# A change to a kernel

A Trainium2 kernel in raw Bass. Each change is traced through the code before it is run; then its result is given, and at the end why.

## The inputs

From the reference program:

~~~python
D_MODEL = 1024
BATCH = 1
SEQ = 512
DEPTH = 1
HEAD_DIM = 64
A_HEADS = 6
A_BRANCHES = ((128, 1), (512, 4), (2048, 16))
B_HEADS = 4
B_KEY_DIM = 32
B_VAL_DIM = 64
B_GATE_RANK = 16
B_GATE_TAU = 16.0
B_CHUNK = 16
C_HEADS = 6
C_BLOCK = 256
C_TOPK = 3
C_QCHUNK = 16
REL_BUCKETS = 32
REL_MAX_DIST = 2048
D_FF = 4 * D_MODEL
EPS = 1e-6
NEG_INF = -1e30
A_WIDTH = A_HEADS * HEAD_DIM
B_QK = B_HEADS * B_KEY_DIM
B_WIDTH = B_HEADS * B_VAL_DIM
C_WIDTH = C_HEADS * HEAD_DIM
MIX_WIDTH = A_WIDTH + B_WIDTH + C_WIDTH
IN_SIZES = (A_WIDTH, A_WIDTH, A_WIDTH, B_QK, B_QK, B_WIDTH, B_WIDTH, B_GATE_RANK, C_WIDTH, C_WIDTH, C_WIDTH)
IN_WIDTH = sum(IN_SIZES)
DEPTH_2 = 2
GRID_W = 64
CTX_LEN = 256
MLA_HEADS = 8
QK_NOPE = 64
QK_ROPE = 32
V_HEAD = 64
Q_LORA = 384
KV_LORA = 256
AXIS_ROPE = QK_ROPE // 2
ROPE_BASE = 10000.0
Q_BLOCK = 128
FNET_GROUPS = 4
FNET_GROUP_W = 64
FNET_W = FNET_GROUPS * FNET_GROUP_W
HYENA_W = 256
HYENA_CONV = 3
FILTER_EMB = 33
FILTER_ORDER = 64
OFF_Q = 0
def setup_inputs(seed=0):
    out = dict(first_inputs(seed))
    for name, value in second_inputs(seed + 1).items():
        if name != "x":
            out[name + "_2"] = value
    return out
def setup_inputs(seed=0):
    import zlib
    import numpy as np
    out = dict(_drawn_inputs(seed))
    spreads = {}
    factors = {'norm1_w': 3.53,
     'gla_b_a': 3.81,
     'gla_norm_w': 8.0,
     'norm2_w': 3.112,
     'final_norm_w': 2.7,
     'ctx_2': 4.752,
     'norm1_g_2': 3.416,
     'q_norm_g_2': 8.0,
     'kv_norm_g_2': 8.0,
     'hy_conv_b_2': 8.0,
     'hy_b1_2': 7.602,
     'hy_freq_2': 8.0,
     'hy_b2_2': 5.654,
     'norm2_g_2': 4.334}
    for name, (base, spread) in spreads.items():
        noise = np.random.default_rng([zlib.crc32(name.encode()), seed]).standard_normal(out[name].shape)
        drawn = base * np.exp(spread * noise) if base else spread * noise
        out[name] = __import__('jax').numpy.asarray(drawn.astype(out[name].dtype))
    for name, factor in factors.items():
        out[name] = (out[name] * factor).astype(out[name].dtype)
    return out
~~~

## The kernel

This version passes the check below. Parts that the changes do not touch are left out, as marked.

~~~python
import math
from contextlib import ExitStack
import numpy as np
import concourse.bass as bass
from concourse import mybir
F32 = mybir.dt.float32
F32R = mybir.dt.float32r
ALU = mybir.AluOpType
ACT = mybir.ActivationFunctionType
AX = mybir.AxisListType
P = 128
D = 1024
KT = D // P
S = 512
SC = 256
T2 = S + SC
DH = 64
EPS = 1e-6
A_HEADS = 6
B_HEADS, B_DK, B_DV, B_RANK, B_CHUNK, B_TAU = 4, 32, 64, 16, 16, 16.0
C_HEADS = 6
NCHUNK = S // B_CHUNK
# ... lines 23 to 26 left out
NOPE, ROPE = 64, 32
# ... lines 28 to 36 left out
STRIP = 640
def rel_bucket(n):
    n = np.maximum(n, 0)
    exact = REL_BUCKETS // 2
    logv = (np.log(np.maximum(n, 1).astype(np.float32) / exact) / np.float32(math.log(REL_MAX / exact)))
    large = np.minimum(exact + (logv * (REL_BUCKETS - exact)).astype(np.int32), REL_BUCKETS - 1)
    return np.where(n < exact, n, large)
def shape_constants():
    f64 = np.float64
    c = {}
    c["ident"] = np.eye(P)
    c["row"] = np.tile(np.arange(11) == 5, (P, 1)).astype(f64)
# ... lines 49 to 55 stand in the diff
    c["bucket_of"][:REL_BUCKETS] = np.arange(REL_BUCKETS)[:, None] == rel_bucket(dist)[None, :]
    times = (dist <= 128) * 1.0 + (dist % 4 == 0) + (dist % 16 == 0)
    log_a = np.where((dist >= 0) & (times > 0), np.log(np.maximum(times, 1)), NEG)
    c["log_reach"] = np.zeros((P, STRIP))
    c["log_reach"][:A_HEADS] = log_a
    c["log_reach"][A_HEADS:A_HEADS + C_HEADS] = np.where(dist >= 0, 0.0, NEG)
    inv = (np.float32(10000.0) ** (-np.arange(0, 16, 2, dtype=np.float32) / 16)).astype(np.float32)
    tok = np.arange(S)
    ang = np.concatenate([(tok // 64).astype(np.float32)[:, None] * inv, (tok % 64).astype(np.float32)[:, None] * inv], 1)
    j = np.arange(ROPE)
    which = j // 16 * 8 + j % 8
    c["rope"] = np.tile(np.cos(ang)[:, which].T, (P // ROPE, 1))
    c["rope_sin"] = np.tile(np.sin(ang)[:, which].T, (P // ROPE, 1))
    first_half = np.where(np.arange(P) % 16 < 8, 1.0, -1.0)
    c["sign"] = np.stack([-first_half, first_half], 1)
    g = np.arange(P)
    same = g[:, None] // 64 == g[None, :] // 64
# ... lines 73 to 80 stand in the diff
    return np.ascontiguousarray(table.reshape(k // P, P, m).transpose(1, 0, 2).reshape(P, -1))
def sequence_tables():
    out = {}
    for L, name in ((S, "x"), (SC, "c")):
        t = np.arange(L)
# ... lines 86 to 102 left out
        ang = (np.float32(2.0 * math.pi) * t.astype(np.float32)[:, None] / np.float32(L) * fr).astype(np.float32)
# ... lines 104 to 114 left out
    flat, at = [], {}
    for k, rows in out.items():
        at[k] = (len(flat), len(rows), rows[0].shape[1])
# ... lines 118 to 123 left out
    plan, at = {}, 0
# ... lines 125 to 138 left out
        self.sems, self.counts, self.at = {}, {}, {}
# ... lines 140 to 143 left out
    def did(self, name, key):
        name, part = PART_OF.get(name, (name, None))
        key = key if part is None else (part, key)
        assert (name, key) not in self.at, (name, key)
        self.counts[name] = self.counts.get(name, 0) + 1
        self.at[name, key] = self.counts[name]
        return self.sem(name), 1
    def when(self, name, key):
        name, part = PART_OF.get(name, (name, None))
        key = key if part is None else (part, key)
        return self.sem(name), (self.known[name, key] if self.known else 1)
# ... lines 155 to 157 left out
    def did(self):
        self.total += 16
        return self.sem, 16
def build(nc, dr, out_t, plan, known):
    with ExitStack() as top:
        led = Ledger(nc, top, known)
        did, when = led.did, led.when
# ... lines 165 to 177 left out
        C = {n: keep("c_" + n, [P, CONST_W[n]]) for n in CONSTS if n not in ("bucket_of", "log_reach", "rope_sin")}
# ... lines 179 to 188 left out
        def place(name, shape, offset, dtype=F32):
            assert arena + offset + 4 * int(np.prod(shape[1:])) <= nc.sbuf_usable_end, name
            return nc.alloc_sbuf_tensor_at(name, shape, dtype, offset=arena + offset)
        HS_1 = place("normed_1", [P, 2, KT, S], 0, F32R)
        V = place("values", [P, S // P, D], 32768)
# ... lines 194 to 196 left out
        bucket_of = place("c_bucket_of", [P, STRIP], 70656)
        log_reach = place("c_log_reach", [P, STRIP], 73216)
# ... lines 199 to 201 left out
                 [again(f"att_prob_odd_{i}", [(i + 1) * P], kept, at)
                  for i, (kept, at) in enumerate((("s_fw1", 0), ("c_dft64", 0), ("s_fw3", 4 * S), ("c_rope", 0)))]]
        ST = [place("strips_0", [P, S], 86016), place("strips_1", [P, S], 88064), again("strips_2", [S], "s_fw3"), B_[:, 4, :]]
        cond_in = place("cond_in", [P, 3, 2 * KT], 86016)
        att_st = place("att_stat", [P, 8, 4], 110784)
# ... lines 207 to 214 stand in the diff
        gla["state"] = beside("state", [NCHUNK, DH], 0)
        mix_6, mix_7 = tile("mix_6", 7), tile("mix_7", 8)
        HS_T1 = place("mix_split_1", [P, 2, KT, S], 0, F32R)
        G1 = place("hidden_1", [P, 2, 2 * GROUP, S], 32768, F32R)
        act_tmp_1 = place("hidden_tmp_1", [P, 2, S], 65536)
# ... lines 220 to 238 left out
        VH = place("v_heads", [P, 2, MH * 2 * DH], 73760, F32R)
# ... lines 240 to 259 left out
        psum = top.enter_context(nc.psum_tensor("psum", [P, 8, 512], F32))
# ... lines 261 to 268 left out
        def bank(b, w=512, n=1):
            if n == 1:
                return psum[:, b, 0:w]
            return psum[:, b:b + 2, :].rearrange("p b w -> p (b w)")[:, 0:w]
# ... lines 273 to 279 left out
        bank_of = {}
# ... lines 281 to 314 left out
        MOD_LATE = [(t, half) for half in range(2) for t in range(48)]
# ... lines 316 to 326 left out
        def in1_kept(i, b):
            dst, src = in1_home(i), psum[:, b, :]
            if i not in [q for q, _ in PAIRS]:
                return dst, src
            dst, src = (x.rearrange("p (b c) -> p b c", c=P) for x in (dst, src))
            return dst[:, :, ::-1], src
# ... lines 333 to 338 left out
            return IN1[BEFORE + u] if BEFORE + u < len(IN1) else None
        GATE, VT, PAIR, KTOK, U_AT, CARRY, GATES, ROOTS = 4, 14, 18, 50, 53, 81, (105, 113), 102
        SPLIT_MIX = {113: 0, 114: 1, 115: 2, 116: 5, 117: 6, 118: 3, 119: 4}
        OUT_ORDER, OUT_CUTS = [0, 1, 2, 5, 6, 3, 4, 7], (2, 4, 6, 7)
        def gap_step(h):
# ... lines 344 to 354 stand in the diff
            pr, r = divmod(h - CARRY - 7 - n, 8)
            return pr if r == 0 and 0 <= pr < 2 else None
        def prob_columns(u, i):
            x = att_pt[u % 2]
            if i == 0:
                return x[:, 0:P].unsqueeze(1)[:, :, ::-1]
# ... lines 361 to 453 left out
        def tensor_program(pe):
# ... lines 455 to 528 left out
            def product_as_made(tag, tiles, x, ranges, x_ready, evac, bs, at, order=range(KT), places=None, ends=True):
                for k in range(KT + 1):
                    if k < KT:
                        pe.wait_ge(*when(*x_ready(k)[0]))
                    for parts, kk in ((((0, 0), (1, 0)), k), (((0, 1),), k - 1)):
# ... lines 534 to 537 left out
                        for (i, _), b, load in zip(tiles, bs, at):
# ... lines 539 to 543 left out
                            for part_w, part_x in parts:
                                for r, (lo, hi) in enumerate(ranges):
                                    to, c = (r, 0) if places is None else places[r]
# ... lines 547 to 645 left out
            def project_values(half, banks):
                for t in range(4):
                    bank_of["v1", half, t] = banks[t]
                for s in range(4):
                    j = split_at[use_load("w_v1", (half, s), split=True)]
                    pe.wait_ge(*when(lo_of(j), j))
                    for jj in range(2):
# ... lines 653 to 659 left out
                        if jj:
                            m.then_inc(*did("gemm", ("v1", half, s)))
# ... lines 662 to 665 left out
            def linear_at(h):
                def home(step):
                    b = bank_of["gla", step] = take(1, "gla")
                    wait_bank(b)
                    return b
                if h == GATE:
                    b = home("gate")
                    pe.wait_ge(*when(*in1_keep(16)))
                    m = pe.matmul(bank(b), small["w_a2"][0:B_RANK, :], B_[0:B_RANK, 4, :], start=True, stop=True)
                    m.then_inc(*did("gla_pe", "gate"))
                    freed[b] = [("gla_vec", "z")]
                if h in (VT, VT + 2):
                    f = (h - VT) // 2
                    b = home(("vt", f))
                    for t in range(4):
                        pe.wait_ge(*when("in1_vec" if t % 2 else "in1_act", ("v", 0, t)))
                        m = pe.transpose(psum[:, b, t * P:(t + 1) * P], V[:, t, f * P:(f + 1) * P], C["ident"][:, :])
                    m.then_inc(*did("gla_pe", ("vt", f)))
                    freed[b] = [("gla_vec" if f else "gla_act", ("vt", f))]
                if PAIR <= h < PAIR + 2 * B_CHUNK:
                    s, pr = divmod(h - PAIR, 2)
                    n = NCHUNK * (B_CHUNK - s)
                    b = home(("pairs", s, pr))
                    pe.wait_ge(*when("gla_pool", ("qk_decay", s)))
                    m = pe.matmul(bank(b, n), C["spread"][64 * pr:64 * pr + 64, :], gla["decays"][64 * pr:64 * pr + 64, s % 2, 0:n],
                                  start=True, stop=True)
                    m.then_inc(*did("gla_pe", ("pairs", s, pr)))
                    freed[b] = [("gla_vec", ("times_v", s, pr))]
                if h == KTOK:
                    b = home("ktok")
                    pe.wait_ge(*when("gla_pool", "k_end"))
                    for t in range(4):
                        m = pe.transpose(psum[:, b, t * P:(t + 1) * P], gla["kt"][:, t * P:(t + 1) * P], C["ident"][:, :])
                    m.then_inc(*did("gla_pe", "ktok"))
                    freed[b] = [("gla_act", "ktok")]
                if u_step(h) is not None:
                    i = u_step(h)
# ... lines 703 to 715 stand in the diff
                    if part + pr == 0:
                        pe.wait_ge(*when("gla_vec", ("state", NCHUNK - 1)))
                        pe.wait_ge(*when("gla_pool", "q_in"))
                    for n in range(max(1, 4 * part), 4 * part + 4):
                        for hd in (2 * pr, 2 * pr + 1):
                            r0 = 64 * (hd % 2)
                            m = pe.matmul(psum[r0:r0 + DH, b, n * B_CHUNK:(n + 1) * B_CHUNK], gla["state"][32 * hd:32 * hd + 32, n - 1, :],
                                          gla["eb"][32 * hd:32 * hd + 32, n * B_CHUNK:(n + 1) * B_CHUNK], start=True, stop=True)
                    if part == 7:
                        m.then_inc(*did("gla_pe", ("carried", pr)))
                        freed[b] = [("gla_vec", ("whole", pr))]
                if carry_after(h, 4) is not None:
                    pr = carry_after(h, 4)
                    b = home(("mean", pr))
                    pe.wait_ge(*when("gla_vec", ("square", pr)))
                    m = pe.matmul(bank(b), C["mean64"][:, :], gla["vT"][:, pr, :], start=True, stop=True)
                    m.then_inc(*did("gla_pe", ("mean", pr)))
                    freed[b] = [("gla_vec", ("mean", pr))]
            def logits(n):
                p, i = ATT[n][0] // 2, ATT[n][1]
                bs = [take(1, "row") for _ in range(2)]
# ... lines 737 to 740 left out
                for j, b in enumerate(bs):
                    bank_of["att", "logits", n + j] = b
                    q, keys = (QK[64 * j:64 * j + DH, p % 2, side, :] for side in range(2))
# ... lines 744 to 756 left out
            def values(p):
# ... lines 758 to 761 left out
                if p == 0:
                    for half in range(2):
                        for t in range(4):
                            pe.wait_ge(*when("in1_vec" if t % 2 else "in1_act", ("v", half, t)))
# ... lines 766 to 1308 left out
        def vector_program(ve):
# ... lines 1310 to 1351 left out
            def normed_steps(tag, HS, ranges, gain, shift, what="spread", at=0):
# ... lines 1353 to 1382 left out
                        ve.scalar_tensor_tensor(out=x[:, a:z], in0=x[:, a:z], scalar=gain(t), in1=bank(bank_of[tag, "spread"] + r, z - a),
                                                op0=ALU.mult, op1=ALU.mult).then_inc(*did(tag + "_vec", ("scaled", t, r)))
# ... lines 1385 to 1415 left out
            def late_modulation():
                yield
                for n, (t, half) in enumerate(MOD_LATE):
                    if n % 2 == 0:
                        yield
                    if t == 0:
                        ve.wait_ge(late_cond_sem, 32 * (half + 1))
# ... lines 1423 to 1442 left out
            def strips_at(h):
                if h == 3:
                    ve.wait_ge(*when("strips_pe", "rows"))
                    ve.tensor_tensor(bias_rows[0:NH, :], bank(2, STRIP, 2)[0:NH, :], log_reach[0:NH, :], ALU.add).then_inc(*did("strips_vec", "rows"))
            def linear_at(h):
                Bc, la, kt, eb, VT_, ACC, D1, E_ = (gla[n] for n in ("b", "la", "kt", "eb", "vT", "acc", "decays", "mul"))
                ST_ = gla["state"]
                Q = B_[:, 0, :]
                if h == GATE:
                    ve.wait_ge(*when("gla_pe", "gate"))
                    ve.tensor_scalar(la[:, :], bank(bank_of["gla", "gate"]), vec("gla_b"), None, ALU.add).then_inc(*did("gla_vec", "z"))
                    ve.wait_ge(*when(*in1_keep(6)))
                    ve.tensor_scalar(Q, Q, B_DK ** -0.5, None, ALU.mult).then_inc(*did("gla_vec", "q_scaled"))
                if h == GATE + 2:
                    ve.wait_ge(*when("gla_act", "softplus"))
                    ve.scalar_tensor_tensor(out=la[:, :], in0=la[:, :], scalar=0.0, in1=eb[:, :], op0=ALU.min, op1=ALU.subtract).then_inc(*did("gla_vec", "log_gate"))
                    ve.wait_ge(*when("gla_vec", "log_gate"))
                    ve.tensor_scalar(la[:, :], la[:, :], 1.0 / B_TAU, None, ALU.mult).then_inc(*did("gla_vec", "log_decay"))
                    ve.wait_ge(*when("gla_vec", "log_decay"))
                    ve.wait_ge(inputs_rest.sem, REST)
                    ve.tensor_tensor_scan(Bc[:, :], C["not_first"][:, :], la[:, :], 0.0, ALU.mult, ALU.add).then_inc(*did("gla_vec", "b"))
                if h == VT + 3:
                    ve.wait_ge(*when("gla_pe", ("vt", 1)))
                    ve.tensor_copy(VT_[:, 1, :], bank(bank_of["gla", ("vt", 1)])).then_inc(*did("gla_vec", ("vt", 1)))
                if PAIR <= h < PAIR + 2 * B_CHUNK:
                    s, pr = divmod(h - PAIR, 2)
                    w, n = B_CHUNK - s, NCHUNK * (B_CHUNK - s)
                    b = bank_of["gla", ("pairs", s, pr)]
                    ve.wait_ge(*when("gla_pe", ("pairs", s, pr)))
                    if s == 0:
                        ve.wait_ge(*when("gla_act", ("vt", 0)))
                        ve.wait_ge(*when("gla_vec", ("vt", 1)))
                        ve.tensor_tensor(ACC[:, pr, :], bank(b), VT_[:, pr, :], ALU.mult).then_inc(*did("gla_vec", ("times_v", s, pr)))
                    else:
                        ve.wait_ge(*when("gla_vec", ("add", s - 1, pr) if s > 1 else ("times_v", 0, pr)))
                        ve.tensor_tensor(cut(E_[:, pr, :], s), bank(b, n).rearrange("p (c w) -> p c w", w=w), ch(VT_[:, pr, :])[:, :, 0:w],
                                         ALU.mult).then_inc(*did("gla_vec", ("times_v", s, pr)))
                        ve.wait_ge(*when("gla_vec", ("times_v", s, pr)))
# ... lines 1481 to 1483 left out
                if s is not None:
                    j, w = s % 2, B_CHUNK - s
                    if s > 1:
                        ve.wait_ge(*when("gla_pe", ("pairs", s - 2, 1)))
                    elif s == 0:
                        ve.wait_ge(*when("gla_vec", "b"))
                        ve.wait_ge(*when("n1_pool", ("lo", KT - 1, 0)))
                        ve.wait_ge(*when("n1_vec", ("lo", KT - 2, 0)))
# ... lines 1492 to 1500 stand in the diff
                            continue
                        if n == 1:
                            ve.wait_ge(*when("gla_act", "decay"))
                        ve.wait_ge(*when("gla_vec", ("state", n - 1)))
                        ve.scalar_tensor_tensor(out=ST_[:, n, :], in0=ST_[:, n - 1, :], scalar=gla["dec"][:, n:n + 1], in1=u, op0=ALU.mult,
                                                op1=ALU.add).then_inc(*did("gla_vec", ("state", n)))
                if carry_after(h, 1) is not None:
                    pr = carry_after(h, 1)
                    ve.wait_ge(*when("gla_pe", ("carried", pr)))
                    ve.wait_ge(*when("gla_vec", ("add", B_CHUNK - 1, pr)))
                    ve.tensor_tensor(ACC[:, pr, B_CHUNK:], psum[:, bank_of["gla", ("carried", pr)], B_CHUNK:], ACC[:, pr, B_CHUNK:], ALU.add).then_inc(*did("gla_vec", ("whole", pr)))
                    ve.wait_ge(*when("gla_vec", ("whole", pr)))
                    ve.tensor_tensor(VT_[:, pr, :], ACC[:, pr, :], ACC[:, pr, :], ALU.mult).then_inc(*did("gla_vec", ("square", pr)))
                if carry_after(h, 5) is not None:
                    pr = carry_after(h, 5)
                    ve.wait_ge(*when("gla_pe", ("mean", pr)))
                    ve.tensor_scalar(VT_[:, pr, :], bank(bank_of["gla", ("mean", pr)]), EPS, None, ALU.add).then_inc(*did("gla_vec", ("mean", pr)))
                if h in (ROOTS + 2, ROOTS + 3):
                    pr = h - ROOTS - 2
                    ve.wait_ge(*when("gla_act", ("root", pr)))
                    ve.scalar_tensor_tensor(out=VT_[:, pr, :], in0=VT_[:, pr, :], scalar=vec("gla_norm", pr), in1=ACC[:, pr, :], op0=ALU.mult,
                                            op1=ALU.mult).then_inc(*did("gla_vec", ("normed", pr)))
                if h - 2 in GATES:
                    pr = GATES.index(h - 2)
                    x = (la, kt)[pr]
                    ve.wait_ge(*when("gla_pool", ("gate_one", pr)))
                    ve.reciprocal(x[:, :], x[:, :]).then_inc(*did("gla_vec", ("gate_inverse", pr)))
                if h - 4 in GATES:
                    pr = GATES.index(h - 4)
                    ve.wait_ge(*when("gla_pool", ("gate", pr)))
                    ve.wait_ge(*when("gla_vec", ("normed", pr)))
                    ve.tensor_tensor(B_[:, 2 + pr, :], (la, kt)[pr][:, :], VT_[:, pr, :], ALU.mult).then_inc(*did("gla_vec", ("mix", pr)))
# ... lines 1533 to 1552 left out
            def prob_t(n):
# ... lines 1554 to 1559 left out
                ve.tensor_copy(prob_columns(u, i), bank(bank_of["att", "turn", n], (i + 1) * P).rearrange("p (t q) -> p t q", q=P)).then_inc(*did("att_vec", ("probT", n)))
            def mix(p):
# ... lines 1562 to 1564 left out
                ve.tensor_copy(mix_1(p if p < 3 else p + 2), two(bank(bank_of["att", "values", p]))).then_inc(*did("att_vec", ("mix", p)))
# ... lines 1566 to 2036 left out
            def attention_2(l):
# ... lines 2038 to 2048 left out
                    ve.tensor_tensor(QH[64:96, h % 3, 0:S], x, C["rope"][m:m + 32, :], ALU.mult).then_inc(*did(tag + "_vec", ("q_cos", h)))
# ... lines 2050 to 2062 left out
                            ve.tensor_copy(q_turn[:, lo:hi], psum[:, bank_of[tag, "rope", p, r], 0:hi - lo]).then_inc(*did(tag + "_vec", ("rope", p, r)))
# ... lines 2064 to 2102 left out
                def mix(hv):
                    u, n0 = halves[hv]
                    h, q = units[u][0], units[u][1] + items[n0][1] * P
                    r0 = 64 * (h % 2)
# ... lines 2107 to 2148 left out
        def scalar_program(ac):
            at = [0]
            def split_hi(upto):
                while at[0] <= upto and at[0] < len(loads):
# ... lines 2153 to 2160 left out
                    ac.copy(WS[:, j % SPLIT_RING, 0, 0:w], ring_of(i, 0, w)).then_inc(*did("split_hi", j))
            def stage(name, index):
                split_hi(load_at[name, index] + AHEAD)
            def fetch(dst, src, group):
                ac.dma_start(dst, src).then_inc(*group.did())
            def square(tag, n, src, dsts, a, z, gain=1.0):
# ... lines 2167 to 2169 left out
                ac.activation(dst[:, a:z], src[:, a:z], ACT.Square, scale=gain).then_inc(*did(tag + "_act", ("square", n)))
            def root(tag, nt, n, factor=1, c=0):
                ac.wait_ge(*when(tag + "_pe", "sums"))
                ac.activation(sum_rows(nt, c), psum[0:nt, bank_of[tag, "sums"], 0:P], ACT.Sqrt, bias=vec("eps", 0 if factor == 1 else 1, nt),
                              scale=factor / n).then_inc(*did(tag + "_act", ("root", c)))
            def square_part(norm, n, p):
# ... lines 2176 to 2178 left out
                ac.activation(SQ[:, min(n, 1), a:z], X[:, n, a:z], ACT.Square, scale=1.0).then_inc(*did(square_tag(norm, n, p) + "_act", ("square", n)))
# ... lines 2180 to 2186 left out
            def root_table(n, x=None):
                ac.activation(rs[:, 0:1], vec("eps") if x is None else x, ACT.Sqrt).then_inc(*did("table_act", n))
# ... lines 2189 to 2191 left out
            def normed_steps(tag, HS, ranges, shift, at=0):
                for t in range(KT):
                    for r, (a, z) in enumerate(ranges):
                        tmp, hi = scaled_at(tag, t, a, z), HS[:, 0, t, a - at:z - at]
                        ac.wait_ge(*when(tag + "_vec", ("scaled", t, r)))
                        if shift is None:
                            ac.copy(hi, tmp).then_inc(*did(tag + "_act", ("hi", t, r)))
                            continue
                        ac.activation(hi, tmp, ACT.Identity, bias=shift(t, r), scale=1.0).then_inc(*did(tag + "_act", ("hi", t, r)))
                        if t % 2:
                            if t > 1:
                                ac.wait_ge(*when(tag + "_pool", ("lo", t - 2, r)))
                            ac.activation(SQF[:, a:z], tmp, ACT.Identity, bias=shift(t, r), scale=1.0).then_inc(*did(tag + "_act", ("whole", t, r)))
                    yield
            def linear_at(h):
                Bc, la, kt, eb, VT_, D1 = (gla[n] for n in ("b", "la", "kt", "eb", "vT", "decays"))
                if h == GATE + 1:
                    ac.wait_ge(*when("gla_vec", "z"))
                    ac.activation(eb[:, :], la[:, :], ACT.Abs).then_inc(*did("gla_act", "abs"))
                    ac.wait_ge(*when("gla_act", "abs"))
                    ac.activation(eb[:, :], eb[:, :], ACT.Exp, scale=-1.0).then_inc(*did("gla_act", "exp"))
                    ac.wait_ge(*when("gla_act", "exp"))
                    ac.activation(eb[:, :], eb[:, :], ACT.Ln, bias=1.0).then_inc(*did("gla_act", "softplus"))
                if h == GATE + 4:
                    ac.wait_ge(*when("gla_vec", "b"))
                    ac.activation(gla["dec"][:, :], ch(Bc[:, :])[:, :, B_CHUNK - 1], ACT.Exp).then_inc(*did("gla_act", "decay"))
                    ac.activation(eb[:, :], Bc[:, :], ACT.Exp).then_inc(*did("gla_act", "exp_b"))
                if h == GATE + 5:
                    ac.wait_ge(*when("gla_pool", "to_end"))
                    ac.activation(kt[:, :], kt[:, :], ACT.Exp).then_inc(*did("gla_act", "exp_to_end"))
                if h == VT + 1:
                    ac.wait_ge(*when("gla_pe", ("vt", 0)))
                    ac.copy(VT_[:, 0, :], bank(bank_of["gla", ("vt", 0)])).then_inc(*did("gla_act", ("vt", 0)))
                s = gap_step(h)
                if s is not None:
                    j, n = s % 2, NCHUNK * (B_CHUNK - s)
                    ac.wait_ge(*when("gla_vec", ("gap", s)))
# ... lines 2229 to 2235 stand in the diff
                        ac.activation(VT_[:, pr, :], VT_[:, pr, :], ACT.Ln).then_inc(*did("gla_act", ("log", pr)))
                    for pr in range(2):
                        ac.wait_ge(*when("gla_act", ("log", pr)))
                        ac.activation(VT_[:, pr, :], VT_[:, pr, :], ACT.Exp, scale=-0.5).then_inc(*did("gla_act", ("root", pr)))
                if h in GATES:
# ... lines 2241 to 2247 stand in the diff
                    ac.wait_ge(*when("gla_vec", ("mix", t - 3)))
                else:
                    p = t if t < 3 else t - 2
                    ac.wait_ge(*when("att_act" if p % 2 else "att_vec", ("mix", p)))
                if t == 0:
                    ac.wait_ge(*when("gemm", ("in1", IN1[-1])))
                ac.copy(two(HS_T1[:, 0, t, :]), mix_1(t)).then_inc(*did("mix1_act", ("hi", t)))
            def exps(n):
# ... lines 2256 to 2258 left out
                ac.activation(x[:, :], x[:, :], ACT.Exp, bias=att_st[:, n % 8, 0:1], scale=1.0,
                              accum_out=att_st[:, n % 8, 1:2]).then_inc(*did("att_act", ("exp", n)))
            def prob(n):
# ... lines 2262 to 2264 left out
                ac.activation(x[:, :], x[:, :], ACT.Identity, scale=att_st[:, n % 8, 3:4]).then_inc(*did("att_act", ("prob", n)))
            def prob_t(n):
# ... lines 2267 to 2272 left out
                ac.copy(prob_columns(u, i), bank(bank_of["att", "turn", n], (i + 1) * P).rearrange("p (t q) -> p t q", q=P)).then_inc(*did("att_act", ("probT", n)))
            def mix(p):
# ... lines 2275 to 2277 left out
                ac.copy(mix_1(p if p < 3 else p + 2), two(bank(bank_of["att", "values", p]))).then_inc(*did("att_act", ("mix", p)))
            def mixers():
# ... lines 2280 to 2297 left out
                def keep(i):
                    if IN1.index(i) % 2 == 0:
# ... lines 2300 to 2302 left out
                        ac.copy(*in1_kept(i, bank_of["in1", i])).then_inc(*did("in1_act", ("keep", i)))
# ... lines 2304 to 2308 left out
                ac.activation(cond_in[:, 1, :], cond_in[:, 0, :], ACT.Exp, scale=-1.0).then_inc(*did("cond_act", "exp"))
# ... lines 2310 to 2315 left out
                for half in range(2):
                    for s in range(4):
                        stage("w_v1", (half, s))
                        half_tick()
                        if s == 3:
                            ac.wait_ge(*when("gemm", ("v1", half, 3)))
                            for t in (0, 2):
                                ac.copy(V[:, t, half * 512:(half + 1) * 512], bank(bank_of["v1", half, t])).then_inc(*did("in1_act", ("v", half, t)))
# ... lines 2324 to 2515 left out
            def in_projection_2(l):
# ... lines 2517 to 2522 left out
                def evac(i):
                    _, kind, j = IN2[i]
                    for r, (a, z) in enumerate(in2_span(l, i)):
                        ps = psum[:, bank_of[tag, i] + r, 0:z - a]
                        if kind == "conv":
                            ac.wait_ge(*when("gemm", (tag, i)))
                            ac.activation(U[:, j, a:z], ps, ACT.Identity, bias=vecs[:, cb + j:cb + j + 1],
                                          scale=vecs[:, cw + 6 + j:cw + 7 + j]).then_inc(*did(tag + "_act", ("conv", j, r)))
# ... lines 2531 to 2614 left out
            def attention_2(l):
# ... lines 2616 to 2621 left out
                def make_pair(p):
# ... lines 2623 to 2625 left out
                    for r, (lo, hi) in enumerate(RG):
                        ac.wait_ge(*when(tag + "_pe", ("q", p, r)))
                        for h in (2 * p, 2 * p + 1):
                            if h > 2:
                                ac.wait_ge(*when(tag + "_pe", ("logits", last_logits[h - 3])))
                            half = psum[64 * (h % 2):64 * (h % 2) + 64, bank_of[tag, "q", p, r], 0:hi - lo]
# ... lines 2632 to 2693 left out
            def block_2(l):
# ... lines 2695 to 2698 left out
                else:
                    normed_split("n3", HS_2X, X1, shift)
                    ac.wait_ge(*when("n3_pe", ("final", 0)))
                    ac.copy(final_rows[:, :], bank(bank_of["n3", "final"])).then_inc(*did("n3_act", "final"))
# ... lines 2703 to 2713 left out
        def gpsimd_program(po):
# ... lines 2715 to 2730 left out
            def normed_steps(tag, HS, ranges, shift, at=0):
                for t in range(KT):
                    for r, (a, z) in enumerate(ranges if t % 2 else ()):
                        po.wait_ge(*when(tag + "_act", ("hi" if shift is None else "whole", t, r)))
# ... lines 2735 to 2753 left out
            def linear_at(h):
                Bc, la, kt, eb, D1 = (gla[n] for n in ("b", "la", "kt", "eb", "decays"))
                if h == GATE + 4:
                    last_b = ch(Bc[:, :])[:, :, B_CHUNK - 1:B_CHUNK].broadcast_to([P, NCHUNK, B_CHUNK])
                    po.wait_ge(*when("gla_vec", "b"))
                    po.tensor_tensor(ch(kt[:, :]), last_b, ch(Bc[:, :]), ALU.subtract).then_inc(*did("gla_pool", "to_end"))
                if h == GATE + 5:
                    po.wait_ge(*when("gla_act", "exp_b"))
                    po.tensor_tensor(eb[:, :], eb[:, :], B_[:, 0, :], ALU.mult).then_inc(*did("gla_pool", "q_in"))
                if h == GATE + 6:
                    po.wait_ge(*when("gla_act", "exp_to_end"))
                    po.wait_ge(*when(*in1_keep(7)))
                    po.tensor_tensor(kt[:, :], kt[:, :], B_[:, 1, :], ALU.mult).then_inc(*did("gla_pool", "k_end"))
                s = gap_step(h)
                if s is not None:
                    j, w = s % 2, B_CHUNK - s
                    x = cut(D1[:, j, :], s)
                    po.wait_ge(*when("gla_act", ("decay", s)))
# ... lines 2772 to 2787 stand in the diff
                    po.wait_ge(*when("gla_act", ("gate_exp", pr)))
                    po.tensor_scalar(x[:, :], x[:, :], 1.0, None, ALU.add).then_inc(*did("gla_pool", ("gate_one", pr)))
                if h - 3 in GATES:
                    pr = GATES.index(h - 3)
                    x = (la, kt)[pr]
                    po.wait_ge(*when("gla_vec", ("gate_inverse", pr)))
                    po.tensor_tensor(x[:, :], x[:, :], B_[:, 2 + pr, :], ALU.mult).then_inc(*did("gla_pool", ("gate", pr)))
# ... lines 2795 to 2798 left out
            def mixers():
# ... lines 2800 to 2815 left out
                for half in range(2):
# ... lines 2817 to 2915 left out
            def attention_2(l):
# ... lines 2917 to 2927 left out
                if l == 0:
                    po.memset(QH[96:128, :, S:T2], 0.0).then_inc(*did(tag + "_pool", "no_turn"))
                    for h in range(MH):
                        m = 32 * (h % 4)
                        po.wait_ge(*when(tag + "_pool", ("q_context", h - 1) if h else "no_turn"))
                        po.wait_ge(*when(tag + "_vec", ("rope", h // 4 * 2, 1)))
# ... lines 2934 to 2965 left out
        def sync_program(sy):
            at = [0]
            def fill(upto):
                while at[0] <= upto and at[0] < len(loads):
# ... lines 2970 to 2978 left out
                    src = dr[name][index % 1000] if name == "tables" else dr[name][index[0]] if name == "w_uv" else dr[name][index]
                    sy.dma_start(ring_of(i, 0, w), src if w == SLOT else src[:, 0:w]).then_inc(ring_sem[i % RING], 16)
# ... lines 2981 to 2987 left out
                sy.dma_start(X[:, 2 * i:2 * i + 2, 0:S], dr["x_t"][:, 2 * i:2 * i + 2, :]).then_inc(x_sem[i], 16)
            fill(2)
            sy.dma_start(cond_in[:, 0, :].rearrange("p (v j) -> p v j", v=2), dr["cond"].rearrange("v (p j) -> p v j", p=P)).then_inc(cond_in_sem, 16)
            for name in ("rel_bias", "w_a2"):
                sy.dma_start(small[name][0:small_rows[name], :], dr[name]).then_inc(*inputs_rest.did())
# ... lines 2993 to 2999 stand in the diff
            sy.wait_ge(rows_sem, 16)
            sy.wait_ge(cond_saved_sem, 16)
            for u in range(NH):
                strip = bass.AP(tensor=ROWS.tensor, offset=ROWS.offset + u * STRIP, ap=[[1, P], [1, S]])
                if u > 1:
                    fill(load_at["w_in1", IN1[min(BEFORE + u, len(IN1) - 1)]] + AHEAD)
                if u == 3:
                    sy.wait_ge(*when("gla_pe", "gate"))
# ... lines 3008 to 3012 left out
            for v in range(2):
                sy.dma_start(cond[:, v, :], COND[v:v + 1, :].broadcast_to([P, D])).then_inc(mod_cond, 16)
# ... lines 3015 to 3024 left out
            for n, (t, half) in enumerate(MOD_LATE):
                if n % 2 == 0:
                    fill(places[n // 2 + 1] + RING)
                if t == 0:
                    if half:
                        sy.wait_ge(*when("late_vec", ("dot", n - 1)))
                    for v in range(2):
                        sy.dma_start(late_cond[:, v, :], COND[v:v + 1, 512 * half:512 * half + 512].broadcast_to([P, 512])).then_inc(late_cond_sem, 16)
                if n > 2:
                    sy.wait_ge(*when("late_vec", ("dot", n - 3)))
                sy.dma_start(late_ring[:, n % 3, :], dr["w_mod"][1, t][:, 512 * half:512 * half + 512]).then_inc(late_sem[n % 3], 16)
# ... lines 3036 to 3107 left out
        at, n = VEC[name]
# ... lines 3109 to 3124 left out
def kernel(**inputs):
    import concourse.bacc as bacc
    from concourse.bass_utils import run_bass_kernel_spmd as run
    arrays, at = lay_out({k: np.asarray(v) for k, v in inputs.items()})
    def blank():
        nc = bacc.Bacc("TRN2", target_bir_lowering=False, num_devices=1)
        dr = {n: nc.dram_tensor("in_" + n, a.shape, F32, kind="ExternalInput").ap() for n, a in arrays.items()}
        return nc, dr, nc.dram_tensor("out_t", (P, KT, S), F32, kind="ExternalOutput").ap()
# ... lines 3133 to 3138 left out
~~~

## The check

Each version is built for the chip and then run in the instruction-level simulator with its race detector on. The run must end, and the outputs must be finite and agree with the reference within bounds. A version can fail by a data race, a semaphore race, a deadlock, NaN or inf, wrong values, a read of memory that it has not written, or a refusal by the build. The simulator fills memory that was never written with NaN and refuses most reads of bytes that still belong to an earlier tile.

## Change 1, to the kernel above

~~~diff
--- before.py
+++ after.py
@@ -49,7 +49,7 @@
     two = (np.arange(P)[:, None] // 32 % 2) == (np.arange(P)[None, :] // 64)
     c["spread"] = two.astype(f64)
     c["mean64"] = (np.arange(P)[:, None] // 64 == np.arange(P)[None, :] // 64) / 64.0
-    c["in_chunk"] = (np.arange(P)[:, None] // B_CHUNK == np.arange(P // B_CHUNK)[None, :]).astype(f64)
+    c["chunk_of"] = (np.arange(P)[:, None] // B_CHUNK % 4 == np.arange(4)[None, :]).astype(f64)
     c["not_first"] = np.tile((np.arange(S) % B_CHUNK != 0).astype(f64), (P, 1))
     dist = S - 1 - np.arange(STRIP)
     c["bucket_of"] = np.zeros((P, STRIP))
@@ -73,8 +73,8 @@
     a = 2 * np.pi * ((g[:, None] % 64) * (g[None, :] % 64) % 64) / 64
     c["dft64"] = np.concatenate([np.cos(a) * same, np.sin(a) * same], 1)
     return {k: v.astype(np.float32) for k, v in c.items()}
-CONSTS = ["ident", "row", "spread", "mean64", "in_chunk", "not_first", "bucket_of", "log_reach", "rope", "rope_sin", "sign", "dft64"]
-CONST_W = {"ident": P, "row": 11, "spread": P, "mean64": P, "in_chunk": P // B_CHUNK, "not_first": S,
+CONSTS = ["ident", "row", "spread", "mean64", "chunk_of", "not_first", "bucket_of", "log_reach", "rope", "rope_sin", "sign", "dft64"]
+CONST_W = {"ident": P, "row": 11, "spread": P, "mean64": P, "chunk_of": 4, "not_first": S,
            "bucket_of": STRIP, "log_reach": STRIP, "rope": S, "rope_sin": S, "sign": 2, "dft64": 2 * P}
 def slots_of(table):
     k, m = table.shape
@@ -207,8 +207,8 @@
         tile = lambda name, i, n=1: place("gla_" + name, [P, n, S] if n > 1 else [P, S], 92352 + 2048 * i)
         gla = {"b": place("gla_b", [P, S], 90176), "dec": place("gla_dec", [P, NCHUNK], 92224), "la": tile("la", 0), "kt": tile("kt", 1),
                "eb": tile("eb", 2), "vT": tile("vT", 3, 2), "acc": tile("acc", 5, 2)}
-        gla["ktok"] = place("gla_ktok", [P, 4, P], 92352)
-        gla["vm"] = [gla["vT"][:, 0, :], gla["vT"][:, 1, :], gla["kt"][:, :]]
+        by_tile = lambda x: x.rearrange("p (t c) -> p t c", c=P)
+        gla["ktok"] = [place("gla_ktok", [P, 4, P], 92352), by_tile(gla["kt"][:, :]), by_tile(gla["vT"][:, 0, :]), by_tile(gla["vT"][:, 1, :])]
         beside = lambda name, shape, at: nc.alloc_sbuf_tensor_at("gla_" + name, [P, *shape], F32, offset=squares_at + at)
         gla["decays"] = beside("decays", [2, S], 0)
         gla["mul"] = beside("mul", [2, S], 4096)
@@ -344,11 +344,14 @@
             s = (h - PAIR + 3) // 2
             return s if (h - PAIR) % 2 and 0 <= s < B_CHUNK else None
         def u_step(h):
-            g, r = divmod(h - U_AT, 6)
-            return 4 * g + r if 0 <= g < 4 and r < 4 else None
+            g, r = divmod(h - U_AT, 12)
+            return 8 * g + 2 * r if 0 <= g < 2 and r < 4 else None
         def u_taken(h):
-            g, r = divmod(h - U_AT, 6)
-            return g if 0 <= g < 4 and r == 4 else None
+            g, r = divmod(h - U_AT, 12)
+            return 2 * g + (r - 4) // 2 if 0 <= g < 2 and r in (4, 6) else None
+        def u_place(n):
+            t, c = divmod(n, 8)
+            return ("u", t // 2, c // 4), (t % 2 * 4 + c % 4) * DH
         def carry_step(h):
             return divmod(h - CARRY, 8) if 0 <= h - CARRY < 16 else None
         def carry_after(h, n):
@@ -703,13 +706,20 @@
                     t, hd = divmod(i, B_HEADS)
                     if i == 0:
                         pe.wait_ge(*when("gla_act", "ktok"))
-                    b = home(("u", t)) if hd == 0 else bank_of["gla", ("u", t)]
-                    pe.wait_ge(*when("gla_pool", ("vm", i)))
-                    m = pe.matmul(psum[32 * hd:32 * hd + 32, b, :], gla["ktok"][:, t, 32 * hd:32 * hd + 32], gla["vm"][i % 3],
-                                  start=True, stop=True)
+                    if i % 8 == 0:
+                        for half in range(2):
+                            home(("u", t // 2, half))
+                    for hd in (hd, hd + 1):
+                        for c in range(4):
+                            for half in range(2):
+                                d, r0 = (hd + c + 2 * half) % B_HEADS, 64 * half
+                                to, at_c = u_place(8 * t + 4 * half + c)
+                                m = pe.matmul(psum[32 * d:32 * d + 32, bank_of["gla", to], at_c:at_c + DH], gla["ktok"][c][r0:r0 + 64, t, 32 * d:32 * d + 32],
+                                              V[r0:r0 + 64, t, d * DH:(d + 1) * DH], start=True, stop=True)
                     m.then_inc(*did("gla_pe", ("u", i)))
-                    if hd == B_HEADS - 1:
-                        freed[b] = [("gla_vec", ("state", 8 * t + 7))]
+                    if i % 8 == 6:
+                        for half in range(2):
+                            freed[bank_of["gla", ("u", t // 2, half)]] = [("gla_vec", ("state", 8 * t + 7))]
                 if carry_step(h) is not None:
                     pr, part = carry_step(h)
                     b = home(("carried", pr)) if part == 0 else bank_of["gla", ("carried", pr)]
@@ -1492,9 +1502,10 @@
                     ve.tensor_tensor(cut(D1[:, j, :], s), ch(Bc[:, :])[:, :, s:], ch(Bc[:, :])[:, :, 0:w], ALU.subtract).then_inc(*did("gla_vec", ("gap", s)))
                 if u_taken(h) is not None:
                     t = u_taken(h)
-                    ve.wait_ge(*when("gla_pe", ("u", 4 * t + 3)))
+                    ve.wait_ge(*when("gla_pe", ("u", 8 * (t // 2) + 6)))
                     for n in range(8 * t, 8 * t + 8):
-                        u = psum[:, bank_of["gla", ("u", t)], n % 8 * DH:(n % 8 + 1) * DH]
+                        to, at_c = u_place(n)
+                        u = psum[:, bank_of["gla", to], at_c:at_c + DH]
                         if n == 0:
                             ve.wait_ge(*when("gla_vec", ("add", B_CHUNK - 1, 1)))
                             ve.tensor_copy(ST_[:, 0, :], u).then_inc(*did("gla_vec", ("state", 0)))
@@ -2229,7 +2240,12 @@
                     ac.activation(D1[:, j, 0:n], D1[:, j, 0:n], ACT.Exp).then_inc(*did("gla_act", ("decay", s)))
                 if h == KTOK + 1:
                     ac.wait_ge(*when("gla_pe", "ktok"))
-                    ac.copy(gla["ktok"][:, :, :].rearrange("p t c -> p (t c)"), bank(bank_of["gla", "ktok"])).then_inc(*did("gla_act", "ktok"))
+                    for c in range(4):
+                        if c == 2:
+                            ac.wait_ge(*when("gla_vec", ("times_v", B_CHUNK - 1, 1)))
+                        m = ac.activation(gla["ktok"][c][:, :, :].rearrange("p t c -> p (t c)"), bank(bank_of["gla", "ktok"]), ACT.Identity,
+                                          scale=C["chunk_of"][:, c:c + 1])
+                    m.then_inc(*did("gla_act", "ktok"))
                 if h == ROOTS:
                     for pr in range(2):
                         ac.wait_ge(*when("gla_vec", ("mean", pr)))
@@ -2241,7 +2257,7 @@
                     pr = GATES.index(h)
                     ac.wait_ge(*when(*in1_keep((8, 9)[pr])))
                     if pr == 0:
-                        ac.wait_ge(*when("gla_pe", ("u", 15)))
+                        ac.wait_ge(*when("gla_pe", ("u", 14)))
                     ac.activation((la, kt)[pr][:, :], B_[:, 2 + pr, :], ACT.Exp, scale=-1.0).then_inc(*did("gla_act", ("gate_exp", pr)))
             def split_mix_1(t):
                 if t in (3, 4):
@@ -2772,16 +2788,6 @@
                     po.tensor_tensor(x, x, ch(B_[:, 0, :])[:, :, s:], ALU.mult).then_inc(*did("gla_pool", ("q_decay", s)))
                     po.wait_ge(*when("gla_pool", ("q_decay", s)))
                     po.tensor_tensor(x, x, ch(B_[:, 1, :])[:, :, 0:w], ALU.mult).then_inc(*did("gla_pool", ("qk_decay", s)))
-                if u_step(h + 2) is not None:
-                    i = u_step(h + 2)
-                    t, hd = divmod(i, B_HEADS)
-                    if i > 2:
-                        po.wait_ge(*when("gla_pe", ("u", i - 3)))
-                    else:
-                        po.wait_ge(*when("gla_pe", "ktok") if i == 2 else when("gla_vec", ("times_v", B_CHUNK - 1, 1)))
-                    src = V[:, t, hd * DH:(hd + 1) * DH].unsqueeze(1).broadcast_to([P, P // B_CHUNK, DH])
-                    po.tensor_tensor(gla["vm"][i % 3].rearrange("p (n v) -> p n v", v=DH), src,
-                                     C["in_chunk"][:, :].unsqueeze(2).broadcast_to([P, P // B_CHUNK, DH]), ALU.mult).then_inc(*did("gla_pool", ("vm", i)))
                 if h - 1 in GATES:
                     pr = GATES.index(h - 1)
                     x = (la, kt)[pr]
@@ -2993,7 +2999,7 @@
             sy.dma_start(bucket_of[:, :], dr["c_bucket_of"]).then_inc(*inputs_strips.did())
             sy.dma_start(log_reach[:, :], dr["c_log_reach"]).then_inc(*inputs_strips.did())
             fill(4)
-            for n in ("in_chunk", "sign", "not_first", "spread", "mean64"):
+            for n in ("chunk_of", "sign", "not_first", "spread", "mean64"):
                 sy.dma_start(C[n][:, :], dr["c_" + n]).then_inc(*inputs_rest.did())
             sy.dma_start(small["fw2"][0:small_rows["fw2"], :], dr["fw2"]).then_inc(*inputs_rest.did())
             fill(load_at["w_in1", filler(1)])
~~~

### Trace

1. Hunks.
- Constants: `in_chunk` [128,8] becomes `chunk_of` [128,4], equal to 1 where `p // 16 % 4 == c`; the name lists follow.
- Placement: `gla["vm"]` goes. `gla["ktok"]` becomes four views: `gla_ktok` (92352, the bytes of `la`), `kt` (94400), `vT[:,0]` (98496), `vT[:,1]` (100544).
- Helpers: `u_step` and `u_taken` get period 12; `u_place` is new.
- TensorE: 16 matmuls per step into two banks, reading `V` directly. The wait on `("vm", i)` goes and `freed` is rewritten.
- VectorE: new wait key, `u` comes from `u_place`.
- ScalarE: four scaled Identity activations replace one copy, with one increment.
- ScalarE gate: waits on `("u", 14)`.
- GpSimd: the `vm` block goes with its waits.
- Sync: DMA name.

2. Steps and keys. `u_step`: h=53..56 gives i=0,2,4,6 and h=65..68 gives i=8,10,12,14. `u_taken`: h=57 t=0, h=59 t=1, h=69 t=2, h=71 t=3. VectorE waits on `("u", 6)` for t=0,1 and `("u", 14)` for t=2,3, and both are produced. `freed` is set at i=6 (t=1, state 15) and i=14 (t=3, state 31), the last readers of those banks. `CARRY` = 81 follows h=71. No key is duplicated or missing.

3. Values. For chunk n = 8t+4·half+c, the tokens are rows 64·half+16c..+15 of tile t. There `p // 16 % 4 == c`, so `ktok[c][r0:r0+64]` keeps only that chunk. For fixed c and half, `hd` takes four consecutive values over two steps (i=0: 0,1; i=2: 2,3), so `d` covers all four heads. `u_place(0)` = (("u",0,0), 0). `u_place(13)` = (("u",0,1), (4+1)·64 = 320). `u_place(31)` = (("u",1,1), 448), ending at 512. Writer and reader use the same function, every partition and column is written once, and every matmul has `start=True, stop=True`. `V[:, t, d*64:(d+1)*64]` is the slice the removed block read. The arithmetic matches.

4. Two row tiles into one bank? The Trainium skill, "PSUM — Partial Sum Buffer", says writes from different row tiles into one bank collide and software must separate them. Inside a step, half 0 (rows 0–63) goes to `("u", t//2, 0)` and half 1 (rows 64–127) to `("u", t//2, 1)`, because `u_place` takes `c // 4` of `4*half + c`. Each bank sees one row tile within the group. Output starts at `32*d` and both operands start at `r0`, so the tile positions are legal. VectorE reads only after the group's last matmul, and the same page says matmuls complete in program order.

5. TensorE reads of `V`. At h=14, `pe.wait_ge(... ("v", 0, t))` runs for t=0..3, and columns 0..255 lie in half 0. The reads are covered by these earlier waits on the same engine.

6. Writes of `ktok[c]` against earlier readers.
- c=0 takes the bytes the old copy took.
- c=1 overwrites `kt`, last read by the transposes; `ac.wait_ge(*when("gla_pe", "ktok"))` covers them.
- c=2,3 overwrite `vT`, read by `times_v`. The wait at c==2 on `("times_v", 15, 1)` (h=49) reaches a count above every earlier `times_v`.
- `C["chunk_of"]` arrives on `inputs_rest`. ScalarE waited on `("gla_vec", "b")` at h=8, which follows `ve.wait_ge(inputs_rest.sem, REST)`. The DMA count is unchanged.
- The activation reads PSUM fp32 with a [128,1] SBUF scale and writes SBUF, which is legal for ScalarE.

7. One increment for four activations: is the last one enough? `m.then_inc(*did("gla_act", "ktok"))` sits on c=3. The four write disjoint tiles and only read the bank, so none reads a neighbour's output. The PSUM page states that the ScalarE queue is strict FIFO and that an engine-attached increment fires on completion. TensorE's wait at i=0 and `freed[b] = [("gla_act", "ktok")]` both rest on that increment. The printed `h == GATE + 4` block gives each activation its own increment, so it is no precedent. The order rests on the FIFO statement alone and is the thinnest point so far.

8. Later writers of the four views.
- `la` at h=105 follows `("u", 14)` on ScalarE.
- `kt` at h=113 follows that same wait, earlier in the ScalarE stream.
- `vT` is next written by `square` at h=89 and 97, after `("carried", pr)`. That matmul follows every u matmul on TensorE, and it also waited on state 31.
All reads by the u matmuls precede these writes.

9. Waits removed with the GpSimd block: `("u", i-3)`, `"ktok"`, `("times_v", 15, 1)`. Did later GpSimd work in `linear_at` lean on them? `gate_one` waits on `gate_exp` and `gate` waits on `gate_inverse`. TensorE formerly learned `times_v` through `vm`; it now learns it through `"ktok"`. GpSimd's read of `V` is gone, leaving no reader to order. GpSimd's other work at these steps is left out.

10. Banks and deadlock. Each group now takes two banks through `home` at h=53 and h=65, held until VectorE finishes state 15 (h=59) and state 31 (h=71). Before, one bank was taken at h=53, 59, 65 and 71 and read four steps later. `take` and `wait_bank` are left out.
- If the two `"gla"` takes at h=53 include the `ktok` bank, `wait_bank` meets `("gla_act", "ktok")` from h=51, which has no cycle.
- At h=65 a reused bank waits on state 15, issued at h=59, which depends only on `("u", 6)`.
- No `"gla"` step takes a bank between h=53 and 65, or between 65 and 81: pairs end at 49, `ktok` is at 50, `carried` starts at 81. So `freed`, unset for those banks until i=6 and i=14, is not consulted early by printed code.
- Two successive takes return distinct banks in the printed `bs = [take(1, "row") for _ in range(2)]` usage. The `"gla"` pool size is not printed.

11. ScalarE's new wait at h=51 on `("times_v", 15, 1)` points back to h=49. That step needs `("pairs", 15, 1)`, then `qk_decay` 15 and `decay` 15 from h=45 on ScalarE. All of these are earlier, so there is no cycle.

12. One constant shrinks by four columns, and the placed tiles keep their offsets.

13. Weighing. No printed line leads to a certain fault. The riskiest new access is TensorE's read of `ktok[0..2]` under the single increment, closed by `pe.wait_ge(*when("gla_act", "ktok"))` with ScalarE's FIFO order. Next is the pair of row tiles, separated by `u_place`. The unseen bank allocator could still yield a shared bank or a stall. The forecast is a pass.

Verdict before the run: it passes the check (chance of passing: 70 in 100).

### Result

The version passed the check. It also gave the right result on a Trainium2 chip.

## Why change 1 passed

A near version failed with a data race:

~~~text
PsumBankConflict: PSUM bank conflict (core 0): PE WRITE(psum) and the earlier PE WRITE(psum) both use PSUM bank 2, partitions 32-63, and nothing orders them: the earlier instruction is PE instruction #560 and engine PE is only synchronized with PE instructions through #537. PSUM collision: two Tensor Engine matmuls from different row tiles (stationary operands at SBUF partitions 32 and 0, tiling mode 32x32) write the same PSUM bank quadrant (partitions 32-63 and 32-63) without ordering. The PE array runs different row tiles of one tiling mode concurrently; on trn2 this is NRT error 1004 (PSUM_COLLISION) at 4 or more fp32 columns per matmul and silently wrong sums at 1-2 columns.
[cut]
~~~

From that version to this one (the hunks that bear on the fault; 4 others are left out):

~~~diff
--- before.py
+++ after.py
@@ -50,5 +50,5 @@
     c["spread"] = two.astype(f64)
     c["mean64"] = (np.arange(P)[:, None] // 64 == np.arange(P)[None, :] // 64) / 64.0
-    c["chunk_side"] = (np.arange(P)[:, None] // B_CHUNK % 2 == np.arange(2)[None, :]).astype(f64)
+    c["chunk_of"] = (np.arange(P)[:, None] // B_CHUNK % 4 == np.arange(4)[None, :]).astype(f64)
     c["not_first"] = np.tile((np.arange(S) % B_CHUNK != 0).astype(f64), (P, 1))
     dist = S - 1 - np.arange(STRIP)
@@ -208,5 +208,6 @@
         gla = {"b": place("gla_b", [P, S], 90176), "dec": place("gla_dec", [P, NCHUNK], 92224), "la": tile("la", 0), "kt": tile("kt", 1),
                "eb": tile("eb", 2), "vT": tile("vT", 3, 2), "acc": tile("acc", 5, 2)}
-        gla["ktok"] = [place("gla_ktok", [P, 4, P], 92352), gla["kt"][:, :].rearrange("p (t c) -> p t c", c=P)]
+        by_tile = lambda x: x.rearrange("p (t c) -> p t c", c=P)
+        gla["ktok"] = [place("gla_ktok", [P, 4, P], 92352), by_tile(gla["kt"][:, :]), by_tile(gla["vT"][:, 0, :]), by_tile(gla["vT"][:, 1, :])]
         beside = lambda name, shape, at: nc.alloc_sbuf_tensor_at("gla_" + name, [P, *shape], F32, offset=squares_at + at)
         gla["decays"] = beside("decays", [2, S], 0)
@@ -344,9 +345,12 @@
             return s if (h - PAIR) % 2 and 0 <= s < B_CHUNK else None
         def u_step(h):
-            g, r = divmod(h - U_AT, 6)
-            return 4 * g + r if 0 <= g < 4 and r < 4 else None
+            g, r = divmod(h - U_AT, 12)
+            return 8 * g + 2 * r if 0 <= g < 2 and r < 4 else None
         def u_taken(h):
-            g, r = divmod(h - U_AT, 6)
-            return g if 0 <= g < 4 and r == 4 else None
+            g, r = divmod(h - U_AT, 12)
+            return 2 * g + (r - 4) // 2 if 0 <= g < 2 and r in (4, 6) else None
+        def u_place(n):
+            t, c = divmod(n, 8)
+            return ("u", t // 2, c // 4), (t % 2 * 4 + c % 4) * DH
         def carry_step(h):
             return divmod(h - CARRY, 8) if 0 <= h - CARRY < 16 else None
@@ -703,13 +707,18 @@
                     if i == 0:
                         pe.wait_ge(*when("gla_act", "ktok"))
-                    b = home(("u", t)) if hd == 0 else bank_of["gla", ("u", t)]
-                    for side in range(2):
-                        for r in range(4):
-                            d, c = (r + hd) % B_HEADS, 2 * r + side
-                            m = pe.matmul(psum[32 * d:32 * d + 32, b, c * DH:(c + 1) * DH], gla["ktok"][side][32 * r:32 * r + 32, t, 32 * d:32 * d + 32],
-                                          V[32 * r:32 * r + 32, t, d * DH:(d + 1) * DH], start=True, stop=True)
+                    if i % 8 == 0:
+                        for half in range(2):
+                            home(("u", t // 2, half))
+                    for hd in (hd, hd + 1):
+                        for c in range(4):
+                            for half in range(2):
+                                d, r0 = (hd + c + 2 * half) % B_HEADS, 64 * half
+                                to, at_c = u_place(8 * t + 4 * half + c)
+                                m = pe.matmul(psum[32 * d:32 * d + 32, bank_of["gla", to], at_c:at_c + DH], gla["ktok"][c][r0:r0 + 64, t, 32 * d:32 * d + 32],
+                                              V[r0:r0 + 64, t, d * DH:(d + 1) * DH], start=True, stop=True)
                     m.then_inc(*did("gla_pe", ("u", i)))
-                    if hd == B_HEADS - 1:
-                        freed[b] = [("gla_vec", ("state", 8 * t + 7))]
+                    if i % 8 == 6:
+                        for half in range(2):
+                            freed[bank_of["gla", ("u", t // 2, half)]] = [("gla_vec", ("state", 8 * t + 7))]
                 if carry_step(h) is not None:
                     pr, part = carry_step(h)
@@ -2231,7 +2241,9 @@
                 if h == KTOK + 1:
                     ac.wait_ge(*when("gla_pe", "ktok"))
-                    for side in range(2):
-                        m = ac.activation(gla["ktok"][side][:, :, :].rearrange("p t c -> p (t c)"), bank(bank_of["gla", "ktok"]), ACT.Identity,
-                                          scale=C["chunk_side"][:, side:side + 1])
+                    for c in range(4):
+                        if c == 2:
+                            ac.wait_ge(*when("gla_vec", ("times_v", B_CHUNK - 1, 1)))
+                        m = ac.activation(gla["ktok"][c][:, :, :].rearrange("p t c -> p (t c)"), bank(bank_of["gla", "ktok"]), ACT.Identity,
+                                          scale=C["chunk_of"][:, c:c + 1])
                     m.then_inc(*did("gla_act", "ktok"))
                 if h == ROOTS:
~~~

The weakest place was the new block of u matmuls, which now use several row tiles of the array. The Trainium skill, "PSUM — Partial Sum Buffer", states the rule: different row tiles may not write one bank at the same time, and software must order them. The message applies it per bank quadrant and agrees.

The near version sent every matmul of tile `t` to one bank, `home(("u", t))`, with operands at `32 * r` and output quadrant `d = (r + hd) % B_HEADS`. Within a step each quadrant has one row tile, but the next step shifts them with no wait between that covers the earlier step's matmuls. Partitions 32-63 are written from row 32 at `hd` = 0 and from row 0 at `hd` = 1. That fits the message's stationary partitions 32 and 0 in mode 32x32. The message names no source lines, so this pair is likely, not certain.

This version uses rows `r0 = 64 * half`, and `u_place` selects the bank by `c // 4` of `4 * half + c`, which is `half`. Each bank of a group is then written from one row tile only, in all four of its steps. The four masked `ktok` copies let a 64-row operand still select one 16-token chunk. The two on `vT` are guarded by the wait on `("times_v", B_CHUNK - 1, 1)`.

The trace in hindsight. Step 4 decided it: `u_place` gives each 64-row tile its own bank. One detail is false: step 10 says that state 15 "depends only on `("u", 6)`", but the printed chain of states also waits on `("add", B_CHUNK - 1, 1)` at state 0 and on `"decay"` at state 1. Both come from earlier steps, so its finding of no cycle there stands.

Step 10 rested on left-out lines (`take`, `wait_bank`, the `"gla"` pool size), and its distinct-banks claim was a guess from the `"row"` usage. The pass settles it: two banks, no stall. Step 9 also left unprinted GpSimd work open, and no race came from it. Step 7's doubt about one increment for four activations is settled for the checker, and the chip run gave the right result. The last step ranked that doubt above the row tiles, but the near version failed on the row tiles.

To carry over. When a change splits a matmul into operands that start at different partition rows, list for each PSUM bank and quadrant the row tiles that write it across consecutive steps, not only inside one step. Two row tiles of one tiling mode on one bank quadrant need a wait or an explicit drain between them, or separate banks or quadrants.
